# A change to a kernel

A Trainium2 kernel in Tile. Each change is traced through the code before it is run; then its result is given, and at the end why.

## The inputs

From the reference program:

~~~python
D_MODEL = 1024
BATCH = 1
SEQ = 256
DEPTH = 1
HG_HEADS = 4
HG_HEAD_K = 128
HG_HEAD_V = 128
HG_KEY = HG_HEADS * HG_HEAD_K
HG_VAL = HG_HEADS * HG_HEAD_V
GLA_HEADS = 4
GLA_HEAD_K = 64
GLA_HEAD_V = 128
GLA_KEY = GLA_HEADS * GLA_HEAD_K
GLA_VAL = GLA_HEADS * GLA_HEAD_V
GLA_GATE_RANK = 16
GLA_GATE_NORMALIZER = 16.0
MIX_WIDTH = HG_VAL + GLA_VAL
IN_SPLITS = (HG_KEY, HG_KEY, HG_VAL, HG_VAL, GLA_KEY, GLA_KEY, GLA_VAL, GLA_GATE_RANK, GLA_VAL)
IN_WIDTH = sum(IN_SPLITS)
CHUNK = 64
PEER_HEADS = 8
PEER_N_KEYS = 128
PEER_N_EXPERTS = PEER_N_KEYS * PEER_N_KEYS
PEER_QUERY_DIM = 256
PEER_HALF = PEER_QUERY_DIM // 2
PEER_TOPK = 16
PEER_BLOCK = 128
EPS = 1e-6
N_BRANCH = 4
BRANCH_W = D_MODEL // 2
DN_HEADS = 4
DN_DK = BRANCH_W // DN_HEADS
DN_DV = BRANCH_W // DN_HEADS
DN_CHUNK = 64
CONV_W = 4
GM_GROUPS = 4
GM_CH = BRANCH_W // GM_GROUPS
GM_CHUNK = 128
SW_HEADS = 8
SW_KV_HEADS = 2
SW_HD = BRANCH_W // SW_HEADS
SW_WINDOW = 128
SW_BLOCK = 128
MEM_LEN = 256
def setup_inputs(seed=0):
    out = dict(first_inputs(seed))
    for name, value in second_inputs(seed + 1).items():
        if name != "x":
            out[name + "_2"] = value
    return out
def setup_inputs(seed=0):
    import zlib
    import numpy as np
    out = dict(_drawn_inputs(seed))
    spreads = {}
    factors = {'hg_lower_logits': 4.292,
     'hg_norm_g': 3.03,
     'gla_norm_g': 2.877,
     'norm_mem_2': 6.334,
     'sinks_2': 120.897,
     'dn_norm_2': 4.532,
     'gm_norm_2': 8.0,
     'spatial_b_2': 5.462,
     'norm2_g': 2.878}
    for name, (base, spread) in spreads.items():
        noise = np.random.default_rng([zlib.crc32(name.encode()), seed]).standard_normal(out[name].shape)
        drawn = base * np.exp(spread * noise) if base else spread * noise
        out[name] = __import__('jax').numpy.asarray(drawn.astype(out[name].dtype))
    for name, factor in factors.items():
        out[name] = (out[name] * factor).astype(out[name].dtype)
    return out
~~~

## The kernel

This version passes the check below. Parts that the changes do not touch are left out, as marked.

~~~python
from contextlib import ExitStack
import numpy as np
import concourse.bass as bass
import concourse.tile as tile
from concourse import mybir
from concourse._compat import with_exitstack
F32 = mybir.dt.float32
F32R = mybir.dt.float32r
BF = mybir.dt.bfloat16
I32 = mybir.dt.int32
U32 = mybir.dt.uint32
AF = mybir.ActivationFunctionType
OP = mybir.AluOpType
AX = mybir.AxisListType
PSUM = bass.MemoryType.PSUM
P = 128
T = 256
NB = T // P
D = 1024
# ... lines 20 to 28 stand in the diff
LEVELS = (1, 2, 4, 8, 16, 32, 64)
C_N1, C_NP, C_NM, C_BG, C_HG, C_CW, C_SB = 0, 8, 16, 24, 26, 34, 82
C_END = 86
# ... lines 32 to 41 stand in the diff
    live = list(gens)
    while live:
        for g in list(live):
            try:
                next(g)
            except StopIteration:
                live.remove(g)
def weave(main, fill, rate):
    due, more, i = 0.0, True, 0
    for waits in main:
        if waits is True:
            next(fill)
            yield
            continue
        due += rate(i) if callable(rate) else rate
        i += 1
        while more and due >= 1.0:
            due -= 1.0
            try:
                next(fill)
            except StopIteration:
                more = False
        yield
    yield from fill
def pace(main, step, fills, gap):
    now, wake = 0.0, {f: 0.0 for f in fills}
    def go(f):
        try:
            r = next(f)
# ... lines 71 to 83 left out
def until(d, *keys):
    for _ in range(10000):
        if all(k in d for k in keys):
            return
        yield True
    raise KeyError(keys)
def chain(*gens):
    for g in gens:
        yield from g
@with_exitstack
def kernel_body(ctx, tc, I, out, dbg=None):
    nc = tc.nc
    dbg = dbg or {}
# ... lines 97 to 102 stand in the diff
    def slot(name, dt=F32):
# ... lines 104 to 114 stand in the diff
        return t.rearrange("p (c n) -> p c n", c=2)
    def load_to(n, queue=nc.sync):
        while state["next"] < min(n, 4 * G_END):
            i = state["next"]
            raw[i] = slot(f"w{i}")
            queue.dma_start(out=raw[i], in_=I["wts"][4 * STREAM[i // 4] + i % 4])
            state["next"] += 1
    def cut(x, hi, lo, eng=None):
        S.copy(hi, x)
        (eng or V).tensor_tensor(out=lo, in0=x, in1=hi.bitcast(F32), op=OP.subtract)
# ... lines 125 to 131 stand in the diff
    def wt(g, c):
        i = 4 * g + c // 2
        load_to(i + 1 + state["depth"])
        cut_to(i + 1 + state["ahead"])
        return chunks(raw[i])[:, c % 2]
    def wt2(g, c):
        wt(g, c)
        return [p[:, c % 2] for p in parts[4 * g + c // 2]]
    xv = I["x"].rearrange("o (b p) d -> p (o b) d", p=P)
    xr = [slot(f"x{b}") for b in range(NB)]
    mats = cpool.tile([P, 4, P], F32, name="mats")
    ident, tri, low, up = [mats[:, i] for i in range(4)]
    chan = cpool.tile([P, C_END], F32, name="chan")
    lvl = cpool.tile([P, 7, P], F32, name="lvl")
    w_low = slot("w_low")
    w_glow, w_gup = w_low[:, :KC * 16].rearrange("p (c n) -> p c n", c=KC), w_low[:16, 512:768]
    rows = cpool.tile([P, R_END], F32, name="rows")
    nc.sync.dma_start(out=xr[0], in_=xv[:, 0])
    nc.sync.dma_start(out=mats, in_=I["mats"])
    nc.sync.dma_start(out=xr[1], in_=xv[:, 1])
    nc.sync.dma_start(out=chan, in_=I["chan"])
    load_to(4)
    nc.sync.dma_start(out=w_glow, in_=I["w_glow"].rearrange("p (c n) -> p c n", c=KC))
    nc.sync.dma_start(out=w_gup, in_=I["gla_w_gate_up"][0])
    load_to(6)
    nc.sync.dma_start(out=rows, in_=I["rows"][:, :R_END].to_broadcast([P, R_END]))
    load_to(8)
    nc.sync.dma_start(out=lvl, in_=I["lvl"])
    def row(i, name, queue=S):
        t = slot(name)
        queue.dma_start(out=t, in_=I["gains"][i:i + 1].to_broadcast([P, D]))
# ... lines 163 to 170 left out
    G.iota(iota16, pattern=[[1, 16]], base=0, channel_multiplier=0, allow_small_or_imprecise_dtypes=True)
    def bank(name, tag="pj"):
        return psum.tile([P, 512], F32, tag=tag, name=name)
    def bank4(name, tag="ps"):
        return bank(name, tag).rearrange("p (a b) -> p a b", b=P)
    def small(name, *shape, dt=F32, bufs=2):
        return work.tile([P, *shape], dt, tag=name, name=name, bufs=bufs)
    def rstd(ss, n, scale, name, eps=EPS):
        t = small(f"rsa{n}", n)
        V.tensor_scalar(t, ss, scale, eps, op0=OP.mult, op1=OP.add)
        r = small(f"rsb{n}", n)
        if state["pool"]:
            G.tensor_tensor(out=r, in0=t, in1=mhalf.to_broadcast([P, n]), op=OP.pow)
            return r
        ri, u = r.bitcast(I32), small(f"rsc{n}", n)
        V.tensor_single_scalar(ri, t.bitcast(I32), 1, op=OP.logical_shift_right)
        V.tensor_scalar(ri, ri, -1.0, float(0x5F3759DF), op0=OP.mult, op1=OP.add)
        for _ in range(3):
            V.scalar_tensor_tensor(u, r, -0.5, r, op0=OP.mult, op1=OP.mult)
            V.tensor_tensor(out=u, in0=u, in1=t, op=OP.mult)
            V.scalar_tensor_tensor(r, u, 1.5, r, op0=OP.add, op1=OP.mult)
        return r
    state["pool"] = True
    def row_rstd(x, width, name, junk=None):
        ss = small("ss", 1)
        j = slot(f"{name}_sq") if junk is None else junk
        S.activation(j[:, :width], x, AF.Square, accum_out=ss)
        return rstd(ss, 1, 1.0 / width, name)
    def rstd2(ss):
        t = small("rst2", 2)
        V.tensor_scalar(t[:, 0:1], ss[:, 0:1], ss[:, 1:2], EPS, op0=OP.add, op1=OP.add)
        G.tensor_tensor(out=t[:, 1:2], in0=t[:, 0:1], in1=mhalf, op=OP.pow)
        return t[:, 1:2]
    def halves_rstd(x, junk, adds, meanwhile=lambda: None):
        ss = small("ssh", 2)
        for nh in range(2):
            s = slice(nh * 512, (nh + 1) * 512)
            adds[nh](s)
            S.activation(junk[:, s], x[:, s], AF.Square, scale=D ** -0.5, accum_out=ss[:, nh:nh + 1])
# ... lines 210 to 212 left out
    def transposed(x, put, n=KC, scale=None):
        for h in range(n // 4):
            pt = bank4("pt")
            for c in range(4):
                cc = 4 * h + c
                if scale is None:
                    TE.transpose(pt[:, c], x[:, cc * P:(cc + 1) * P], ident)
                else:
                    TE.matmul(pt[:, c], x[:, cc * P:(cc + 1) * P], scale, start=True, stop=True)
            yield
            put(h, pt)
        yield
    def put_into(dst):
        def put(h, pt):
            o = dst[:, 4 * h:4 * h + 4]
            if h % 2:
                V.tensor_copy(o, pt)
            else:
                S.copy(o, pt)
        return put
    def gained(o, pt, gain, h):
        V.tensor_tensor(out=o, in0=pt, in1=gain[:, 4 * h:4 * h + 4, None].to_broadcast([P, 4, P]), op=OP.mult)
    def mm3(ps, first, second, start, stop):
        (fh, fl), (sh, sl) = first, second
        TE.matmul(ps, fh, sh, start=start, stop=False)
        TE.matmul(ps, fh, sl, start=False, stop=False)
        TE.matmul(ps, fl, sh, start=False, stop=stop)
    def proj_tok(g, xT, name, n=KC, c0=0, w0=0):
        ps = bank(name)
        for c in range(n):
            x = xT(c0 + c)
            if isinstance(x, tuple):
                mm3(ps, x, wt2(g, w0 + c), c == 0, c == n - 1)
            else:
                TE.matmul(ps, x, wt(g, w0 + c), start=c == 0, stop=c == n - 1)
            if c % 2:
                yield
        return ps
    def proj_chan(ps, g, cb, xT):
        s = slice(cb * P, (cb + 1) * P)
        for c in range(KC):
            x = xT(c)
            if isinstance(x, tuple):
                mm3(ps, [w[:, s] for w in wt2(g, c)], x, c == 0, c == KC - 1)
            else:
                TE.matmul(ps, wt(g, c)[:, s], x, start=c == 0, stop=c == KC - 1)
    def scaled(x, name):
        xs = slot(f"{name}_s")
# ... lines 261 to 273 stand in the diff
                for c in range(4):
                    S.activation(t[:, c], pt[:, c], AF.Copy, scale=chan[:, C_N1 + 4 * h + c:C_N1 + 4 * h + c + 1])
            cut(t, xh[h][:, :, tb], xl[h][:, :, tb])
        xs = scaled(xr[b], f"n1{b}")
        yield
        yield from transposed(xs, put)
    def xT_all(c):
        return xh[c // 4][:, c % 4], xl[c // 4][:, c % 4]
    def xT_of(b):
        def f(c):
            return tuple(t[c // 4][:, c % 4, b * P:(b + 1) * P] for t in (xh, xl))
        return f
# ... lines 286 to 288 left out
    gls_ = slot3("gls", 2 * KC, 16, F32R)
    gls = gls_[:, :KC], gls_[:, KC:]
    def bounds():
        V.tensor_tensor(out=lb[:, 0], in0=l0, in1=l1, op=OP.max)
        V.tensor_tensor(out=lb[:, 1], in0=l0, in1=lb[:, 0], op=OP.subtract)
        V.tensor_tensor(out=lb[:, 2], in0=l1, in1=lb[:, 0], op=OP.subtract)
        S.activation(lb[:, 1:3], lb[:, 1:3], AF.Exp)
        V.tensor_tensor(out=lb[:, 3], in0=lb[:, 1], in1=lb[:, 2], op=OP.add)
        V.reciprocal(lb[:, 4], lb[:, 3])
        V.tensor_tensor(out=fb, in0=lb[:, 2], in1=lb[:, 4], op=OP.mult)
        V.tensor_scalar(fb, fb, 0.5, None, op0=OP.mult)
        V.tensor_tensor(out=fa, in0=lb[:, 1], in1=lb[:, 4], op=OP.mult)
        V.tensor_tensor(out=fa, in0=fa, in1=fb, op=OP.add)
        V.tensor_scalar(nfb, fb, -1.0, None, op0=OP.mult)
        cut(w_glow, gls[0], gls[1])
    q1 = [slot3(f"q1{b}", 6) for b in range(NB)]
    k1 = [slot3(f"k1{b}", 6) for b in range(NB)]
    f1 = [slot3(f"f1{b}", 6) for b in range(NB)]
    v1 = [slot3(f"v1{b}", 8) for b in range(NB)]
    og = [slot3(f"og{b}", 8) for b in range(NB)]
    def chan_pair(g, hh, name):
        ps = bank(name)
        for j in range(2):
            proj_chan(ps[:, j * T:(j + 1) * T], g, 2 * hh + j, xT_all)
        return ps
    def by_block(ap, b):
        return ap.rearrange("p (j b t) -> p j b t", j=2, b=NB)[:, :, b]
    def front_chan():
        two = psum.tile([P, 2, 512], F32, tag="acc", bufs=1, name="hf")
        pss = [bank("hf"), bank("hf"), two[:, 0], two[:, 1]]
        for c in range(KC):
            for cb in range(4):
                mm3(pss[cb][:, :T], [w[:, cb * P:(cb + 1) * P] for w in wt2(G_IN, c)], xT_all(c), c == 0, c == KC - 1)
        for h in range(4):
            th = small("th", 512)[:, :T]
            S.activation(th, pss[h][:, :T], AF.Tanh, scale=0.5)
            for b in range(NB):
                t = th[:, b * P:(b + 1) * P]
# ... lines 327 to 333 stand in the diff
        glow = slot("glow")[:16, :T]
        V.tensor_copy(glow, ps[:16, :T])
        for hh in range(2):
            ps = chan_pair(G_IN + 1, hh, "hq")
            th = small("th", 512)
            S.activation(th, ps, AF.Tanh, scale=0.5)
            ph = slot("ph")[:, :512]
            S.activation(ph, ps, AF.Copy, scale=0.5)
            for b in range(NB):
                V.scalar_tensor_tensor(q1[b][:, 2 * hh:2 * hh + 2], by_block(th, b), 1.0, by_block(ph, b),
                                       op0=OP.add, op1=OP.mult)
            if hh == 0:
                pz = bank("gz")
                for j in range(2):
                    TE.matmul(pz[:, j * T:(j + 1) * T], w_gup[:, j * P:(j + 1) * P], glow, start=True, stop=True)
                za, zm = small("th", 512), slot("zm")[:, :512]
                for j in range(2):
                    bg = chan[:, C_BG + j:C_BG + j + 1]
                    s = slice(j * T, (j + 1) * T)
                    S.activation(za[:, s], pz[:, s], AF.Abs, bias=bg)
                    V.tensor_scalar(zm[:, s], pz[:, s], bg, 0.0, op0=OP.add, op1=OP.min)
                S.activation(za, za, AF.Exp, scale=-1.0)
                S.activation(za, za, AF.Ln, bias=one)
                V.tensor_tensor(out=zm, in0=zm, in1=za, op=OP.subtract)
                for b in range(NB):
                    S.activation(f1[b][:, 4:6], by_block(zm, b), AF.Exp, scale=1.0 / 16.0)
            yield
        ps = chan_pair(G_IN + 2, 0, "gq")
        for b in range(NB):
            S.activation(q1[b][:, 4:6], by_block(ps, b), AF.Copy, scale=64.0 ** -0.5)
        yield
        ps = chan_pair(G_IN + 2, 1, "gk")
        for b in range(NB):
            S.copy(k1[b][:, 4:6], by_block(ps, b))
        yield
    def gate_tok(dst, ps, gain):
        th = small("th", 512)
        S.activation(th, ps, AF.Tanh, scale=0.5)
# ... lines 372 to 390 stand in the diff
        return (h, 0, P) if h < 4 else (4 + (h - 4) // 2, 64 * (h % 2), 64 * (h % 2) + 64)
    def halves(t, m):
        v = t.rearrange("p a (n two m) -> p a n two m", two=2, m=m)
        return v[:, :, :, 0], v[:, :, :, 1]
    mx = {}
    def mixer_levels(b, lag):
# ... lines 397 to 400 left out
        fill = G if b == 0 else V
# ... lines 402 to 404 left out
        todo = []
        def scores(level, kt, qt):
            m = LEVELS[level - 1] if level else 0
            for i0, hs in ((0, (0, 1, 2, 3)), (4, (4, 6)), (6, (5, 7))):
# ... lines 409 to 421 left out
                todo.append((level, o, mask, ps))
        def place():
            for level, o, m, ps in todo:
# ... lines 425 to 428 left out
            todo.clear()
        scores(0, k, q)
        yield
        for m in LEVELS:
            sh = [P, 6, P // (2 * m), m]
            (p0, p1), (s0, _) = halves(pfx, m), halves(sfx, m)
# ... lines 435 to 440 left out
            for _ in range(lag):
# ... lines 442 to 447 left out
        if b + 1 < NB:
# ... lines 449 to 453 left out
    def mixer_state(b):
        _, ql, kl = mx[b]
        for g0, g1 in ((0, 4), (4, 6)):
            pt = bank4("kst_p")
            for t in range(g0, g1):
                TE.transpose(pt[:, t - g0], kl[:, t], ident)
# ... lines 460 to 473 left out
    def mixer_out(b):
        sc, ql, _ = mx[b]
        mix = slot("mix")
        ss = small("ss8", 8)
        pos = []
        for g in range(2):
            po = bank4("o1")
            pos.append(po)
# ... lines 482 to 489 left out
        for g, po in enumerate(pos):
            sq = small("th", 512).rearrange("p (a b) -> p a b", a=4)
            S.activation(sq, po, AF.Square)
            V.tensor_reduce(out=ss[:, 4 * g:4 * g + 4], in_=sq, axis=AX.X, op=OP.add)
            if b == 0:
                rs.append(rstd(ss[:, 4 * g:4 * g + 4], 4, 1.0 / P, "on"))
                if g == 0:
                    V.tensor_tensor(out=mixes[g], in0=po, in1=og[b][:, 0:4], op=OP.mult)
# ... lines 498 to 500 left out
        for g, (m, r) in enumerate(zip(mixes, rs)):
            if b or g:
                V.tensor_tensor(out=m, in0=pos[g], in1=og[b][:, 4 * g:4 * g + 4], op=OP.mult)
# ... lines 504 to 507 left out
        def put(h, pt):
            cut(pt, *[t[:, 4 * h:4 * h + 4] for t in mixT])
        yield from transposed(mix, put_into(mixT) if b else put)
        for nh in range(2):
            ps = yield from proj_tok(G_OUT + nh, lambda c: mixT[:, c] if b else tuple(t[:, c] for t in mixT), "wo")
            o = xr[b][:, nh * 512:(nh + 1) * 512]
            V.tensor_tensor(out=o, in0=ps, in1=o, op=OP.add)
            if b == 0:
                if nh == 0:
# ... lines 517 to 523 stand in the diff
    gw = [cpool.tile([P, 8, 16], F32, name=f"gw{b}") for b in range(NB)]
    act = cpool.tile([P, 8, 16], F32, name="act")
    hn, hnT, rowt, score = {}, {}, {}, {}
    def load_keys():
        rowt["n2"] = row(0, "row_n2")
        sk = [slot3(f"skT{i}", 8) for i in range(2)]
        for i in range(2):
            S.dma_start(out=sk[i], in_=I["skT"][:, i * 1024:(i + 1) * 1024].rearrange("p (h n) -> p h n", h=8))
        rowt["sk"] = sk
    def peer_norm(b):
        if b:
            hn[b] = slot(f"hn{b}")
            r = row_rstd(xr[b], D, "n2", hn[b])
            V.scalar_tensor_tensor(hn[b], xr[b], r, rowt["n2"], op0=OP.mult, op1=OP.mult)
        else:
            r = rstd2(score["ss"])
            for s in (slice(0, 512), slice(512, D)):
                V.scalar_tensor_tensor(hn[b][:, s], xr[b][:, s], r, rowt["n2"][:, s], op0=OP.mult, op1=OP.mult)
        hnT[b] = slot3(f"hnT{b}", 8)
        yield
        yield from transposed(hn[b], put_into(hnT[b]))
    def top8(src, vals, idxs, i):
        o = slice(8 * i, 8 * i + 8)
        if i:
            V.match_replace(out=src, in_to_replace=vals[:, 0:8], in_values=src, imm_value=-3.0e38)
        V.max(out=vals[:, o], in_=src)
        V.max_index(idxs[:, o], vals[:, o], src)
    def peer_scores(b, h):
        if b and (b, h // 4) not in score:
            score[b, h // 4] = slot3(f"score{h // 4}", 8)
# ... lines 554 to 560 stand in the diff
        yield
        psc = bank4("psc")
        for j in range(2):
            k = 2 * h + j
            TE.matmul(psc[:, j], qT[:, j], rowt["sk"][k // 8][:, k % 8], start=True, stop=True)
        s = score[b, h // 4][:, 2 * (h % 4):2 * (h % 4) + 2] if b else small("sc2", 2, P)
# ... lines 567 to 569 left out
    def first_scores():
        ps = [bank("pq"), bank("pq")]
        qT = [small("qT", 2, P)[:, j] for j in range(2)]
        for j in range(2):
            proj_chan(ps[j][:, :P], G_Q, j, lambda c: hnT[0][:, c])
        psc = [bank("psc", "ps")[:, :P] for j in range(2)]
# ... lines 576 to 579 left out
    routed = {}
    def peer_select(b, h):
        yield from until(score, (b, "of", h))
        s = score[b, "of", h]
        tv, ti = small("tv", 2, 16), small("ti", 2, 16, dt=U32)
# ... lines 585 to 588 left out
        cand = small("cand", 16, 16, bufs=1)
        best, pos = small("best", 16), small("pos", 16, dt=U32)
        V.tensor_tensor(out=cand, in0=tv[:, 0, :, None].to_broadcast([P, 16, 16]),
                        in1=tv[:, 1, None, :].to_broadcast([P, 16, 16]), op=OP.add)
        flat = cand.rearrange("p a b -> p (a b)")
        tif = small("tif", 2, 16, dt=BF)
        def places(c0, c1):
            n, c = c1 - c0, slice(c0, c1)
            pa = small("pa", 2, 16, dt=U32)[:, :, :n]
            V.tensor_single_scalar(pa[:, 0], pos[:, c], 4, op=OP.logical_shift_right)
            V.tensor_single_scalar(pa[:, 1], pos[:, c], 15, op=OP.bitwise_and)
            paf = small("paf", 2, 16, dt=BF)[:, :, :n]
            V.tensor_copy(paf, pa)
            sel = small("sel", 2, 16)[:, :, :n]
            oh = small("oh", 2, 16, 16, bufs=1, dt=BF)[:, :, :n]
# ... lines 604 to 606 left out
            V.tensor_reduce(out=sel, in_=oh, axis=AX.X, op=OP.add)
            V.scalar_tensor_tensor(idx[b][:, h, c], sel[:, 0], 128.0, sel[:, 1], op0=OP.mult, op1=OP.add)
# ... lines 609 to 615 left out
        nm, es, ex = small("nm", 1), small("es", 1), small("ex", 16)
        S.activation(nm, best[:, 0:1], AF.Copy, scale=-1.0)
        S.activation(ex, best, AF.Exp, bias=nm, accum_out=es)
        places(8 if first else 0, 16)
        routed[b, h] = True
        yield
        V.reciprocal(es, es)
# ... lines 623 to 674 stand in the diff
                    if s == 9:
                        routed["gu"] = True
                if h == 7 and s == 15 and b + 1 < NB:
# ... lines 678 to 683 stand in the diff
            V.tensor_tensor(out=x[:, s], in0=x[:, s], in1=a.rearrange("p a n -> p (a n)")[:, s], op=OP.add)
        def scale(s):
            V.scalar_tensor_tensor(x[:, s], x[:, s], r, nf[:, s], op0=OP.mult, op1=OP.mult)
        r = halves_rstd(x, junk, (add, add))
        cut_to(4 * Z_GV + 1, G)
# ... lines 689 to 696 stand in the diff
        hh2[b] = slot3(f"hh{b}", 8, P, F32R), slot3(f"hl{b}", 8, P, F32R)
        def put(h, pt):
# ... lines 699 to 705 stand in the diff
        yield
        V.scalar_tensor_tensor(xr[b], xr[b], r, rowt["nf"], op0=OP.mult, op1=OP.mult)
        dump("x2", xr[b], lambda d: d[b * P:(b + 1) * P])
        yield
    mk, mv = {}, {}
    def memory():
        memT = []
        for b in range(NB):
            t = slot(f"mem{b}")
            S.dma_start(out=t, in_=I["mem"].rearrange("o (b p) d -> p (o b) d", p=P)[:, b])
            memT.append(slot3(f"memT{b}", 8))
            def put(h, pt):
                gained(memT[b][:, 4 * h:4 * h + 4], pt, chan[:, C_NM:C_NM + 8], h)
            ts = scaled(t, f"nm{b}")
            yield
            yield from transposed(ts, put)
        mk[0] = slot3("mk", 4, T)
        for b in range(NB):
            ps = bank("mk")
            for j in range(4):
                proj_chan(ps[:, j * P:(j + 1) * P], G_MEM, j, lambda c: memT[b][:, c])
# ... lines 727 to 729 left out
        for b in range(NB):
            ps = yield from proj_tok(G_MEM + 1, lambda c: memT[b][:, c], "mv")
# ... lines 732 to 735 left out
    def pre2(b):
        hT[b] = slot3(f"hT{b}", 8)
        def put(h, pt):
            s = slice(4 * h, 4 * h + 4)
            gained(hT[b][:, s], pt, chan[:, C_NP:C_NP + 8], h)
        xs = scaled(xr[b], f"np{b}")
        yield
        yield from transposed(xs, put)
    def pre2_cut(b):
        hh2[b] = slot3(f"hh{b}", 8, P, F32R), slot3(f"hl{b}", 8, P, F32R)
        cut(hT[b], *hh2[b])
# ... lines 747 to 751 left out
    def qkv(b):
        qkvT = []
        for g in range(3):
            ps = bank("qkv")
            for cb in range(4):
                proj_chan(ps[:, cb * P:(cb + 1) * P], G_QKV + b * AGAIN + g, cb, h_of(b))
                yield
            yield
            raw_ = slot("qkvr")[:, :4 * (P + 3)].rearrange("p (a b) -> p a b", a=4)
# ... lines 761 to 765 left out
            if b + 1 < NB:
# ... lines 767 to 769 left out
            for cb in range(4):
                cw = chan[:, C_CW + 4 * (4 * g + cb):C_CW + 4 * (4 * g + cb) + 4]
                S.activation(dst[:, cb], raw_[:, cb, 0:P], AF.Copy, scale=cw[:, 0:1])
                for tap in range(1, 4):
                    V.scalar_tensor_tensor(dst[:, cb], raw_[:, cb, tap:tap + P], cw[:, tap:tap + 1],
                                           dst[:, cb], op0=OP.mult, op1=OP.add)
                if cb % 2:
                    yield
            th = small("th", 512).rearrange("p (a b) -> p a b", b=P)
            S.activation(th, dst, AF.Tanh, scale=0.5)
            V.scalar_tensor_tensor(dst, th, 1.0, dst, op0=OP.add, op1=OP.mult)
            qkvT.append(dst)
# ... lines 782 to 785 left out
        ps = bank("swk")
# ... lines 787 to 800 left out
        ps = bank(name)
# ... lines 802 to 826 left out
        V.tensor_tensor(out=z, in0=ba[:, 4:8], in1=rows[:, R_DT:R_DT + 4], op=OP.add)
        V.scalar_tensor_tensor(g, z, -1.0, z, op0=OP.mult, op1=OP.min)
        S.activation(g, g, AF.Exp)
        S.activation(g, g, AF.Ln, bias=one)
# ... lines 831 to 834 left out
        V.scalar_tensor_tensor(g, z, 0.0, g, op0=OP.max, op1=OP.add)
        V.scalar_tensor_tensor(g, g, -1.0, nea, op0=OP.mult, op1=OP.mult)
        V.tensor_scalar(beta, beta, 0.5, 0.5, op0=OP.mult, op1=OP.add)
        yield
        ps = bank4("gc")
# ... lines 840 to 846 left out
        V.tensor_tensor(out=ekd, in0=ps[:, 0, 4:8], in1=gc, op=OP.subtract)
        S.activation(egc, gc, AF.Exp)
        S.activation(ekd, ekd, AF.Exp)
        V.tensor_scalar(hb, beta, 0.5, None, op0=OP.mult)
# ... lines 851 to 856 left out
        S.activation(dL, dL, AF.Exp, scale=-1.0)
        yield
        V.scalar_tensor_tensor(nbe, beta, -1.0, egc, op0=OP.mult, op1=OP.mult)
        V.tensor_tensor(out=dT, in0=dT, in1=tri[:, None, :].to_broadcast([P, 4, P]), op=OP.mult)
        V.tensor_tensor(out=dL, in0=dL, in1=low[:, None, :].to_broadcast([P, 4, P]), op=OP.mult)
        return beta, egc, ekd, nbe, hb, dT, dL
    st = {}
    def deltanet(b):
# ... lines 865 to 867 left out
        X = slot3("X", 8)
# ... lines 869 to 871 left out
        ps = bank4("l2p")
# ... lines 873 to 897 left out
        pq = bank4("kq")
# ... lines 899 to 901 left out
        V.tensor_tensor(out=dT, in0=pq, in1=dT, op=OP.mult)
# ... lines 903 to 912 left out
        V.tensor_tensor(out=X[:, 4:8], in0=idb, in1=Lm, op=OP.subtract)
# ... lines 914 to 922 left out
        for i in range(2, 8):
# ... lines 924 to 934 left out
            lo, hi = [h_[:, 0:4] for h_ in halves(X, LEVELS[i - 1])][0], [h_[:, 4:8] for h_ in halves(X, LEVELS[i - 1])][1]
# ... lines 936 to 982 left out
        V.tensor_reduce(out=ss, in_=o[:, 4:8], axis=AX.X, op=OP.add)
# ... lines 984 to 1006 left out
    def branch_T(n, b, z=None):
# ... lines 1008 to 1010 left out
            V.tensor_tensor(out=y, in0=y, in1=B2[z, "of", b], op=OP.mult)
# ... lines 1012 to 1015 left out
        def put(h, pt):
            cut(pt, *parts_)
        yield from transposed(y, put, n=4)
# ... lines 1019 to 1035 left out
        ps = bank4("sp")
# ... lines 1037 to 1066 left out
        V.tensor_reduce(out=m, in_=sc, axis=AX.X, op=OP.max)
        V.scalar_tensor_tensor(m, m, sc_, sk, op0=OP.mult, op1=OP.max)
        V.tensor_scalar(nm, m, -1.0, None, op0=OP.mult)
        V.tensor_tensor(out=es, in0=sk, in1=m, op=OP.subtract)
# ... lines 1071 to 1076 left out
        V.tensor_tensor(out=su, in0=su, in1=es, op=OP.add)
# ... lines 1078 to 1102 left out
        V.tensor_tensor(out=y.rearrange("p (h d) -> p h d", h=8), in0=po.rearrange("p (h d) -> p h d", h=8),
                        in1=su[:, :, None].to_broadcast([P, 8, 64]), op=OP.mult)
        B2["y", UP_C, b] = y
        yield
    def memory_attn(b):
# ... lines 1108 to 1134 left out
        po = bank4("mo")
# ... lines 1136 to 1140 left out
        y = slot(f"ym{b}")[:, :512]
        V.tensor_tensor(out=y.rearrange("p (h d) -> p h d", h=4), in0=po,
                        in1=su[:, :, None].to_broadcast([P, 4, P]), op=OP.mult)
# ... lines 1144 to 1146 left out
    def gate_proj(n):
        for b in range(NB):
            gates[b, n] = slot(f"gate{b}{n}")
        for nh in range(2):
            for b in range(NB):
                ps = yield from proj_tok(G_GATE + 3 * n + nh, h2_of(b), "gate")
                S.activation(gates[b, n][:, nh * 512:(nh + 1) * 512], ps, AF.Tanh, scale=0.5)
                yield
    mg = {}
    def merge(n):
        order = [(nh, b) for nh in range(2) for b in range(NB)] if n < 3 else [
            (nh, b) for b in range(NB) for nh in range(2)]
        for nh, b in order:
            yield from until(yT, (b, n))
            ps = yield from proj_tok(G_GATE + 3 * n + 2, lambda c: (yT[b, n][0][:, c], yT[b, n][1][:, c]), "up", n=4, w0=4 * nh)
            s = slice(nh * 512, (nh + 1) * 512)
            gt = gates[b, n][:, s]
            if n == 0:
                if nh == 0:
                    mg[b] = slot(f"mg{b}")
                V.scalar_tensor_tensor(mg[b][:, s], gt, 1.0, ps, op0=OP.add, op1=OP.mult)
            else:
                V.scalar_tensor_tensor(gt, gt, 1.0, ps, op0=OP.add, op1=OP.mult)
                V.tensor_tensor(out=mg[b][:, s], in0=mg[b][:, s], in1=gt, op=OP.add)
            yield
    fin = {}
    def finish_T(b):
        fin[b] = slot3(f"mh{b}", 8, P, F32R), slot3(f"ml{b}", 8, P, F32R)
        def put(h, pt):
            hi, lo = [t[:, 4 * h:4 * h + 4] for t in fin[b]]
            S.activation(hi, pt, AF.Copy, scale=0.5)
            V.scalar_tensor_tensor(lo, pt, 0.5, hi.bitcast(F32), op0=OP.mult, op1=OP.subtract)
        yield from transposed(mg[b], put)
    def finish(b):
        mh, ml = fin[b]
        o = slot(f"o{b}")
        ss = small("ssh", 2)
        for nh in range(2):
            ps = yield from proj_tok(G_O2 + nh, lambda c: (mh[:, c], ml[:, c]), "o2")
            S.activation(small("th", 512), ps, AF.Square, scale=D ** -0.5, accum_out=ss[:, nh:nh + 1])
            if nh:
                r = rstd2(ss)
            s = slice(nh * 512, (nh + 1) * 512)
            V.tensor_tensor(out=o[:, s], in0=ps, in1=rowt["np"][:, s], op=OP.mult)
            yield
        for nh in range(2):
            s = slice(nh * 512, (nh + 1) * 512)
            V.scalar_tensor_tensor(o[:, s], o[:, s], r, xr[b][:, s], op0=OP.mult, op1=OP.add)
            nc.sync.dma_start(out=out[0][b * P:(b + 1) * P, s], in_=o[:, s])
        yield
    def both(f, *a, **k):
        for b in range(NB):
            yield from f(*a, b, **k)
    n0, n1 = norm1(0), norm1(1)
    for g, n in ((n0, 0), (n1, 0), (n0, 0), (n1, 1), (n0, 1), (n1, 2), (n0, 3), (n1, 4)):
        next(g, None)
        cut_to(n)
    run(n0, n1)
    bounds()
    state.update(ahead=3, share=3)
    run(front_chan())
# ... lines 1208 to 1235 stand in the diff
    def block2_consts():
        rowt["nf"] = row(1, "row_nf")
        wsm = [slot3(f"wsm{i}", 3, 264) for i in range(3)]
        for c in range(KC):
            S.dma_start(out=wsm[c // 3][:, c % 3], in_=I["w_small"][:, c * 264:(c + 1) * 264])
        B2["w_small"] = wsm
# ... lines 1242 to 1245 left out
        S.dma_start(out=swT, in_=I["swT"].rearrange("p (g t) -> p g t", g=4))
        V.tensor_tensor(out=swT, in0=swT, in1=tri[:, None, :].to_broadcast([P, 4, P]), op=OP.mult)
        B2["swT"] = swT
    def routes():
        for h in range(1, 8):
            if h == 4:
                state["scored"] = True
            yield from peer_scores(0, h)
            yield from peer_select(0, h)
# ... lines 1255 to 1261 stand in the diff
        for h in range(8):
            yield from until(score, (0, "of", h))
            yield from peer_scores(1, h)
        yield from step(block2_consts)
        state["depth"] = 4
        yield from memory()
        yield from until(routed, ("out", 0))
        yield from pre2(0)
        yield from small_proj(0)
        yield from qkv(0)
        yield from q_proj(G_SWQ, "swq", 0)
        yield from q_proj(G_XMQ, "xmq", 0)
        state["depth"] = 0
        yield from deltanet(0)
        yield from sliding(0)
        yield from memory_attn(0)
        pre2_cut(0)
        yield from until(routed, "gu")
        yield
        for i in range(4):
            cut_to(4 * Z_GU + 1 + i)
            yield
    def rate_routes(i):
        return 1.0 if i < 11 else 0.31
    def rate_shadow(i):
        return 0.0 if state["left"] <= LAST else 1.0 if i < 14 else 0.3 if i < 75 else 0.5 if i < 500 else 1.0
    run(weave(weave(peer(), routes(), rate_routes), shadow(), rate_shadow))
    state["pool"] = True
    rowt["gm"] = slot("row_gm")[:, :512]
    state["share"] = SHARE
    state["ahead"] = -1
    lo, sp = last_out(1), chain(spatial_u(Z_GU, "gmu", [0]), spatial_u(Z_GV, "gmv", [0]))
    next(lo)
    for _ in range(4):
        next(sp)
    next(lo)
    for _ in range(2):
        next(sp)
    run(lo, sp)
    state.update(depth=4, ahead=3)
    run(spatial_u(Z_GU, "gmu", [1]))
    run(spatial_u(Z_GV, "gmv", [1]))
    def tail_main():
        yield from small_proj(1)
        yield from qkv(1)
        yield from q_proj(G_SWQ, "swq", 1)
        yield from q_proj(G_XMQ, "xmq", 1)
        yield from z_silu(Z_GZ, "zgm")
        yield from z_silu(Z_SW, "zsw")
        yield from z_silu(Z_XM, "zxm")
        yield from z_silu(Z_DN, "zdn", gain=rows[:, R_DN:R_DN + P])
# ... lines 1313 to 1317 left out
        for waits in merge(3):
            yield waits
            i += waits is not True
            if i > 6:
                next(turned, None)
# ... lines 1323 to 1325 left out
        yield from both(branch_T, UP_C, z="zsw")
        yield from memory_attn(1)
        yield from both(branch_T, UP_M, z="zxm")
# ... lines 1329 to 1333 left out
        yield from both(branch_T, UP_A, z="zdn")
    rowt["np"] = row(2, "row_np", nc.sync)
    nc.sync.dma_start(out=rowt["gm"], in_=I["rows"][:, R_GM:R_GM + 512].to_broadcast([P, 512]))
    pace(tail_main(), 1.4, (tail_delta(), tail_spatial(0), tail_spatial(1), tail_rest()), 2.2)
    run(finish(0), finish_T(1))
    run(finish(1))
def pack(inputs):
    a = {k: np.asarray(v) for k, v in inputs.items()}
    f = np.float32
    def tiles(w):
# ... lines 1344 to 1348 left out
    o = np.concatenate([[0], np.cumsum([512, 512, 512, 512, 256, 256, 512, 16, 512])])
    hq, hf, hi, hg, gq, gk, gv, gl, gg = [w[:, o[i]:o[i + 1]] for i in range(9)]
    o = np.concatenate([[0], np.cumsum([1536, 512, 4, 4, 1024, 512, 512, 128, 128, 512, 512, 512, 4096])])
    dq, dz, db, da, guv, gz, sq, sk, sv, sz, xq, xz, gt = [w2[:, o[i]:o[i + 1]] for i in range(13)]
    main = np.concatenate([hf, hq, gq, gk, hi, gv, hg, gg], 1)
    wq = a["peer_w_q"][0]
    sq = sq.reshape(D, 2, 4, 64).transpose(0, 2, 1, 3).reshape(D, 512)
    main2 = np.concatenate([dq, sq, xq, guv, gz, sz, xz, dz], 1)
    up = a["w_up_2"][0]
    wts = [tiles(main), tiles(a["w_out"][0]), tiles(wq), tiles(a["w_mem_kv_2"][0]), tiles(main2)]
    for n in (1, 2, 3, 0):
        wts += [tiles(gt[:, 1024 * n:1024 * (n + 1)]), tiles(up[n])]
    wts += [tiles(a["w_out_2"][0])]
    def kmajor(m):
        k, n = m.shape
        return np.ascontiguousarray(m.reshape(k // P, P, n).transpose(1, 0, 2).reshape(P, -1))
    def cols(v):
        return v.reshape(-1, P).T
    chan = np.concatenate([
# ... lines 1368 to 1371 left out
    rows = np.concatenate([a["hg_norm_g"][0], a["gla_norm_g"][0], a["dn_norm_2"][0], a["a_log_2"][0],
                           a["dt_bias_2"][0], a["sinks_2"][0], a["gm_norm_2"][0]])[None]
    gains = np.stack([a["norm2_g"][0], a["norm_f_g"], a["norm_post_2"][0]])
    i = np.arange(P)
    eye = np.eye(P, dtype=f)
    tri = (i[:, None] <= i[None, :]).astype(f)
    low = (i[:, None] > i[None, :]).astype(f)
    mats = np.stack([eye, tri, low, low.T], 1)
    x = i[:, None] ^ i[None, :]
    lv = [(x >= m) & (x < 2 * m) & (i[:, None] < i[None, :]) for m in LEVELS]
    lvl = np.stack(lv, 1).astype(f)
    skT = a["peer_sub_keys"][0].reshape(16, P, P).transpose(2, 0, 1).reshape(P, 16 * P)
    swT = a["spatial_w_2"][0].transpose(2, 0, 1).reshape(P, 4 * P)
# ... lines 1385 to 1398 stand in the diff
        aps[name] = nc.dram_tensor(f"in_{name}_dram", v.shape, mybir.dt.from_np(v.dtype),
                                   kind="ExternalInput").ap()
    out = nc.dram_tensor("out_0_dram", (1, T, D), F32, kind="ExternalOutput").ap()
    with tile.TileContext(nc) as tc:
        kernel_body(tc, aps, out)
    r = _run(nc, [arrays], core_ids=[0])
    return r.results[0]["out_0_dram"]
~~~

## The check

Each version is built for the chip and then run in the instruction-level simulator with its race detector on. The run must end, and the outputs must be finite and agree with the reference within bounds. A version can fail by a data race, a semaphore race, a deadlock, NaN or inf, wrong values, a read of memory that it has not written, or a refusal by the build. The simulator fills memory that was never written with NaN and refuses most reads of bytes that still belong to an earlier tile. Tile gives a tile its slot at its first write; tiles of one tag take their slots in the order in which the code first writes them, while other ready work may be reordered; a deadlock over slots is found when the kernel is built. The race detector takes semaphore waits and drains, with what follows from them, as order. Queue order serves between TensorE's matmuls and transposes, except in the row-tile case below; on another engine it does not order a compute instruction's write after an earlier compute instruction's read, whatever the distance. It also counts as data races, when nothing orders them, two engines on one PSUM bank and 32-partition quadrant, reads included; two matmuls from different row tiles of one tiling mode into one bank and quadrant; and two Pool instructions in which different Q7 cores both read or both write the same 16 partitions, the cores being counted from each operand's start partition. A wait on an engine's compute instruction covers its earlier compute instructions. Most reads of SBUF or PSUM bytes last written under another tensor's name are refused, padding included.

## Change 1, to the kernel above

~~~diff
--- before.py
+++ after.py
@@ -20,9 +20,9 @@
 KC = D // P
 EPS = 1e-6
 NEG = -1.0e30
-AHEAD = 5
-LAG = 12
-N_SLOT = 45
+AHEAD = 3
+LAG = 2
+N_SLOT, N_PAIR = 34, 7
 ZW = 7.0
 SHARE, AH, LAST = 2, 2, 4
 SC_OF = (0, 1, 2, 3, 4, 6, 5, 7)
@@ -32,10 +32,10 @@
 R_HN, R_GN, R_DN, R_AL, R_DT, R_SK = 0, 128, 256, 384, 388, 392
 R_END = R_GM = 400
 M_ID, M_TRI, M_LOW, M_UP = 0, 1, 2, 3
-(G_IN, G_V, G_G, G_OUT, G_Q, G_V2, G_MEM, G_QKV, G_SWQ, G_XMQ, Z_GU, Z_GV, G_AGAIN, Z_GZ, Z_SW, Z_XM, Z_DN, G_GATE,
- G_O2, G_END) = (0, 3, 5, 7, 9, 10, 15, 17, 20, 21, 22, 23, 24, 29, 30, 31, 32, 33, 45, 47)
+(G_IN, G_V, G_G, G_OUT, G_Q, G_MEM, G_QKV, G_SWQ, G_XMQ, Z_GU, Z_GV, G_AGAIN, Z_GZ, Z_SW, Z_XM, Z_DN, G_GATE,
+ G_O2, G_END) = (0, 3, 5, 7, 9, 13, 15, 18, 19, 20, 21, 22, 27, 28, 29, 30, 31, 43, 45)
 AGAIN = G_AGAIN - G_QKV
-STREAM = (*range(10), 3, 4, *range(10, 22), *range(15, 20), *range(22, 40))
+STREAM = (*range(22), *range(15, 20), *range(22, 40))
 SPLIT = ((G_IN, G_Q), (Z_GU, G_AGAIN), (Z_GZ, G_END))
 UP_B, UP_C, UP_M, UP_A = 0, 1, 2, 3
 def run(*gens):
@@ -97,6 +97,7 @@
     V, S, G, TE = nc.vector, nc.scalar, nc.gpsimd, nc.tensor
     cpool = ctx.enter_context(tc.tile_pool(name="consts", bufs=1))
     big = ctx.enter_context(tc.tile_pool(name="big", bufs=N_SLOT))
+    pairs = ctx.enter_context(tc.tile_pool(name="pairs", bufs=N_PAIR))
     work = ctx.enter_context(tc.tile_pool(name="work", bufs=2))
     psum = ctx.enter_context(tc.tile_pool(name="psum", bufs=3, space=PSUM))
     ctx.enter_context(tc.manual_schedule())
@@ -104,11 +105,13 @@
         return big.tile([P, 1024], dt, tag="slot", name=name)
     def slot3(name, n, w=P, dt=F32):
         return slot(name, dt)[:, :n * w].rearrange("p (a b) -> p a b", b=w)
+    def pair(name, dt=F32):
+        return pairs.tile([P, 2048], dt, tag="pair", name=name)
     def dump(name, ap, view):
         if name in dbg:
             nc.sync.dma_start(out=view(dbg[name]), in_=ap)
     raw, parts = {}, {}
-    state = {"next": 0, "cut": 0, "depth": 8, "ahead": 8, "share": 2}
+    state = {"next": 0, "cut": 0, "depth": 8, "ahead": N_PAIR - 2, "share": 2}
     def is_split(i):
         return any(4 * a <= i < 4 * b for a, b in SPLIT)
     def chunks(t):
@@ -125,7 +128,8 @@
     def cut_to(n, eng=None):
         for i in range(state["cut"], min(n, state["next"])):
             if is_split(i):
-                hi, lo = slot(f"wh{i}", F32R), slot(f"wl{i}", F32R)
+                wp = pair(f"wp{i}", F32R)
+                hi, lo = wp[:, :1024], wp[:, 1024:]
                 cut(raw[i], hi, lo, eng or (G if state["pool"] and i % state["share"] == 0 else V))
                 parts[i] = chunks(hi), chunks(lo)
         state["cut"] = max(state["cut"], min(n, state["next"]))
@@ -261,13 +265,13 @@
         r = row_rstd(x, D, name, xs)
         V.tensor_scalar(xs, x, r, None, op0=OP.mult)
         return xs
-    xT = [slot3(f"xT{b}", 8) for b in range(NB)]
     xh = [slot3(f"xh{i}", 4, T, F32R) for i in range(2)]
     xl = [slot3(f"xl{i}", 4, T, F32R) for i in range(2)]
     def norm1(b):
         tb = slice(b * P, (b + 1) * P)
+        xT = slot3(f"xT{b}", 8)
         def put(h, pt):
-            t = xT[b][:, 4 * h:4 * h + 4]
+            t = xT[:, 4 * h:4 * h + 4]
             if b == 0:
                 gained(t, pt, chan[:, C_N1:C_N1 + 8], h)
             else:
@@ -327,7 +331,7 @@
                 V.tensor_scalar(f1[b][:, h], t, fb[:, h:h + 1], fa[:, h:h + 1], op0=OP.mult, op1=OP.add)
                 V.tensor_scalar(k1[b][:, h], t, nfb[:, h:h + 1], fb[:, h:h + 1], op0=OP.mult, op1=OP.add)
         yield
-        state["ahead"] = 8
+        state["ahead"] = N_PAIR - 2
         ps = bank("glow")
         for c in range(KC):
             mm3(ps[:16, :T], [w[:, c] for w in gls], xT_all(c), c == 0, c == KC - 1)
@@ -372,19 +376,23 @@
         V.scalar_tensor_tensor(th, th, 1.0, ps, op0=OP.add, op1=OP.mult)
         V.tensor_tensor(out=dst, in0=th.rearrange("p (h d) -> p h d", h=4),
                         in1=gain[:, None, :].to_broadcast([P, 4, P]), op=OP.mult)
-    def front_v(b):
-        for half in range(2):
-            if b == 0:
-                ps = yield from proj_tok(G_V + half, xT_of(b), "v")
-            else:
-                ps = yield from proj_tok(G_V2 + half, lambda c: xT[b][:, c], "v")
+    def front_both(g, put):
+        ps = [bank("vg") for _ in range(NB)]
+        for c in range(KC):
+            w = wt2(g, c)
+            for b in range(NB):
+                mm3(ps[b], xT_of(b)(c), w, c == 0, c == KC - 1)
+            yield
+        for b in range(NB):
+            put(b, ps[b])
+        yield
+    def front_v(half):
+        def put(b, ps):
             S.copy(v1[b][:, 4 * half:4 * half + 4], ps.rearrange("p (h d) -> p h d", h=4))
-            yield
-    def front_gate(b):
-        for half in range(2):
-            ps = yield from proj_tok(G_G + half, (lambda c: xT[b][:, c]) if b else xT_of(b), "g")
-            gate_tok(og[b][:, 4 * half:4 * half + 4], ps, rows[:, (R_HN, R_GN)[half]:(R_HN, R_GN)[half] + P])
-            yield
+        yield from front_both(G_V + half, put)
+    def front_gate(half):
+        gain = rows[:, (R_HN, R_GN)[half]:(R_HN, R_GN)[half] + P]
+        yield from front_both(G_G + half, lambda b, ps: gate_tok(og[b][:, 4 * half:4 * half + 4], ps, gain))
     s1 = slot3("s1", 8)
     G.memset(s1[:, 4:8], 0.0)
     def head_rows(h):
@@ -517,7 +525,7 @@
                     hn[b], score["ss"] = slot("hn0"), small("ssh", 2)
                 S.activation(hn[b][:, nh * 512:(nh + 1) * 512], o, AF.Square, scale=D ** -0.5,
                              accum_out=score["ss"][:, nh:nh + 1])
-                load_to(4 * G_Q + 6 + 6 * nh)
+                load_to(4 * G_Q + 4 + 2 * nh)
             yield
         dump("h1", xr[b], lambda d: d[b * P:(b + 1) * P])
     idx = [cpool.tile([P, 8, 16], I32, name=f"idx{b}") for b in range(NB)]
@@ -554,7 +562,7 @@
         pq = bank("pq")
         for j in range(2):
             g, cb = divmod(2 * h + j, 4)
-            proj_chan(pq[:, j * P:(j + 1) * P], G_Q + g + 2 * (g > 0), cb, lambda c: hnT[b][:, c])
+            proj_chan(pq[:, j * P:(j + 1) * P], G_Q + g, cb, lambda c: hnT[b][:, c])
             yield
         qT = small("qT", 2, P)
         S.copy(qT, pq[:, :2 * P].rearrange("p (j t) -> p j t", j=2))
@@ -623,52 +631,47 @@
         V.tensor_scalar(gw[b][:, h], ex, es, None, op0=OP.mult)
         routed[b, h, "w"] = True
         yield
-    def gather(table, b, h, s):
-        t = slot(table)
-        G.indirect_dma_start(out=t, out_offset=None, in_=I[table][0],
+    def gather(b, h, s):
+        t = pair("uv")
+        G.indirect_dma_start(out=t, out_offset=None, in_=I["peer_uv"],
                              in_offset=bass.IndirectOffsetOnAxis(ap=idx[b][:, h, s:s + 1], axis=0))
         return t
     acc = {}
     def peer():
         slots = [(b, h, s) for b in range(NB) for h in range(8) for s in range(16)]
-        todo = []
-        for n in range(len(slots) + LAG):
-            if n < len(slots):
-                todo.append(("u", *slots[n]))
-            if n >= LAG:
-                todo.append(("v", *slots[n - LAG]))
-        tiles = {}
-        tiles = {}
-        for i in range(len(todo) + AHEAD):
-            state["left"] = len(todo) + AHEAD - i
-            if i < len(todo):
-                k, b, h, s = todo[i]
-                if k == "u":
-                    yield from until(routed, (b, h))
-                tiles[i] = gather("peer_" + k, b, h, s)
-            if i < AHEAD:
-                continue
-            k, b, h, s = todo[i - AHEAD]
-            t = tiles.pop(i - AHEAD)
-            if k == "u":
+        n = len(slots)
+        tiles, wv = {}, {}
+        for i in range(n + AHEAD + LAG):
+            state["left"] = 2 * (n + AHEAD + LAG - i)
+            if i < n:
+                yield from until(routed, slots[i][:2])
+                tiles[i] = gather(*slots[i])
+            yield
+            j = i - AHEAD
+            if 0 <= j < n:
+                b, h, s = slots[j]
+                t = tiles[j][:, :D]
                 V.scalar_tensor_tensor(t, t, 1.0, hn[b], op0=OP.mult, op1=OP.mult,
                                        accum_out=act[:, h, s:s + 1])
-                if s % 8 == 7:
-                    yield from until(routed, (b, h, "w"))
-                    sl = slice(s - 7, s + 1)
-                    ge = small("ge", 8)
-                    S.activation(ge, act[:, h, sl], AF.Gelu)
-                    V.tensor_tensor(out=gw[b][:, h, sl], in0=gw[b][:, h, sl], in1=ge, op=OP.mult)
-            else:
+                yield from until(routed, (b, h, "w"))
+                ge = small("ge", 1)
+                wv[j] = small("wv", 1, bufs=4)
+                S.activation(ge, act[:, h, s:s + 1], AF.Gelu)
+                S.activation(wv[j], ge, AF.Copy, scale=gw[b][:, h, s:s + 1])
+                if not on_dve(*slots[j]):
+                    dg[j] = small("dg", P, bufs=3)
+                    S.activation(dg[j], ident, AF.Copy, scale=wv[j])
+            j -= LAG
+            if j >= 0:
+                b, h, s = slots[j]
+                t = tiles.pop(j)[:, D:]
                 if h == 0 and s == 0:
                     acc[b] = psum.tile([P, 2, 512], F32, tag="acc", bufs=1, name=f"acc{b}")
-                if b == NB - 1 and h == 7 and s >= 8 and s % 2 == 0:
-                    V.scalar_tensor_tensor(xr[b], t, gw[b][:, h, s:s + 1], xr[b], op0=OP.mult, op1=OP.add)
+                if on_dve(*slots[j]):
+                    V.scalar_tensor_tensor(xr[b], t, wv[j], xr[b], op0=OP.mult, op1=OP.add)
                 else:
-                    dg = small("dg", P, bufs=3)
-                    S.activation(dg, ident, AF.Copy, scale=gw[b][:, h, s:s + 1])
                     for nh in range(2):
-                        TE.matmul(acc[b][:, nh], dg, t[:, nh * 512:(nh + 1) * 512],
+                        TE.matmul(acc[b][:, nh], dg[j], t[:, nh * 512:(nh + 1) * 512],
                                   start=h == 0 and s == 0, stop=h == 7 and s == 15)
                 if b == NB - 1 and h == 7 and 8 <= s < 12:
                     load_to(4 * Z_GU + 2 * (s - 7), S)
@@ -678,6 +681,9 @@
                     run(peer_out(b))
                     routed["out", b] = True
             yield
+    dg = {}
+    def on_dve(b, h, s):
+        return b == NB - 1 and h == 7 and s >= 8 and s % 2 == 0
     def last_out(b):
         x, junk, a, nf = xr[b], hn[b], acc[b], rowt["nf"]
         def add(s):
@@ -689,8 +695,8 @@
         yield
         r2 = halves_rstd(x, junk, (scale, scale), lambda: cut_to(4 * Z_GV + 2, V))
         dump("x2", x, lambda d: d[b * P:(b + 1) * P])
-        dg = small("dg", P, bufs=3)
-        V.tensor_scalar(dg, ident, r2, None, op0=OP.mult)
+        dr = small("dg", P, bufs=3)
+        V.tensor_scalar(dr, ident, r2, None, op0=OP.mult)
         cut_to(4 * Z_GV + 4, G)
         yield
         hT[b] = slot3(f"hT{b}", 8)
@@ -699,7 +705,7 @@
             s = slice(4 * h, 4 * h + 4)
             gained(hT[b][:, s], pt, chan[:, C_NP:C_NP + 8], h)
             cut(hT[b][:, s], *[t[:, s] for t in hh2[b]])
-        yield from transposed(x, put, scale=dg)
+        yield from transposed(x, put, scale=dr)
     def peer_out(b):
         V.tensor_tensor(out=xr[b], in0=xr[b], in1=acc[b].rearrange("p a n -> p (a n)"), op=OP.add)
         r = row_rstd(xr[b], D, "nf")
@@ -1208,28 +1214,16 @@
     half_gains = rows[:, :R_AL].rearrange("p (a b) -> p a b", b=P)
     V.tensor_scalar(half_gains, half_gains, 0.5, None, op0=OP.mult)
     state.update(depth=7, ahead=3)
-    run(weave(chain(front_v(0), front_gate(0)), mixer_levels(0, 2), 1.0))
+    run(weave(chain(front_v(0), front_v(1), front_gate(0), front_gate(1)), mixer_levels(0, 2), 0.5))
     state["depth"] = 0
     load_to(4 * G_Q + 2)
     load_keys()
-    def front_rest():
-        yield from front_gate(1)
-        yield from front_v(1)
-    rest = front_rest()
-    def after(g, n, k):
-        for h, m in ((g, n), (rest, k)):
-            for _ in range(m):
-                next(h, None)
-    mo, pn = mixer_out(0), peer_norm(0)
-    after(mo, 2, 2)
-    run(mo)
-    load_to(53)
-    after(pn, 1, 2)
-    run(pn)
+    run(mixer_out(0))
+    load_to(4 * G_Q + 8)
+    run(peer_norm(0))
     first_scores()
     run(peer_select(0, 0), mixer_state(0))
-    load_to(54)
-    state["pool"] = False
+    state.update(pool=False, ahead=0)
     def step(f, *a):
         f(*a)
         yield
@@ -1255,7 +1249,6 @@
         for h in range(8):
             yield from peer_select(1, h)
     def shadow():
-        yield from rest
         yield from mixer_levels(1, 1)
         yield from mixer_out(1)
         yield from peer_norm(1)
@@ -1385,14 +1378,14 @@
     r = {
         "x": a["x"], "mats": mats, "chan": chan, "rows": rows, "gains": gains, "lvl": lvl, "wts": np.concatenate(wts),
         "w_glow": kmajor(gl), "gla_w_gate_up": a["gla_w_gate_up"], "skT": skT, "swT": swT,
-        "peer_u": a["peer_u"], "peer_v": a["peer_v"], "mem": a["mem_2"],
+        "peer_uv": np.concatenate([a["peer_u"][0], a["peer_v"][0]], 1), "mem": a["mem_2"],
         "w_small": kmajor(np.concatenate([sk, sv, db, da], 1)),
     }
     return {k: np.ascontiguousarray(v) for k, v in r.items()}
 def kernel(**inputs):
     import concourse.bacc as _bacc
     from concourse.bass_utils import run_bass_kernel_spmd as _run
-    nc = _bacc.Bacc("TRN2", target_bir_lowering=False, num_devices=1)
+    nc = _bacc.Bacc("TRN2", target_bir_lowering=False, num_devices=1, dynamic_dma_scratch_size=4096)
     arrays, aps = {}, {}
     for name, v in pack(inputs).items():
         arrays[f"in_{name}_dram"] = v
~~~

### Trace

1. The diff, in order.
   - Constants: AHEAD 3, LAG 2, `N_SLOT, N_PAIR = 34, 7`.
   - Group numbers and STREAM: G_V2 and the second copy of groups 3 and 4 go.
   - A new pool `pairs`: 7 tiles `[P, 2048]`, tag `pair`. `ahead` starts at 5.
   - `cut_to`: the two `slot` tiles become halves of one pair.
   - `norm1`: xT is local.
   - `front_chan`: ahead 5.
   - `front_v`/`front_gate`: both blocks share each weight, using two `pj` banks.
   - `mixer_out` and `peer_scores`: load counts and the Q index.
   - `gather`/`peer`: one 8 KiB row `peer_uv`; new `wv`, `ge`, `dg` tiles.
   - `last_out`: `dg` renamed `dr`.
   - Driver: `rest` is gone, `ahead=0` in the peer phase.
   - `pack`/`kernel`: `peer_uv`, and a DMA scratch of 4096.

2. Do the group numbers agree with STREAM? `range(22)` + 5 + 18 = 45 = G_END. Z_GU is 20, Z_GV 21, G_AGAIN 22. `AGAIN` = 22-15 = 7, and entries 22 to 26 repeat 15 to 19 (QKV 3, SWQ, XMQ). G_Q is 9 to 12, so `G_Q + g` with g 0 to 3 is right. The numbers close.

3. Space. Before: 45 x 4096 = 184320 bytes. After: 34 x 4096 + 7 x 8192 = 139264 + 57344 = 196608, up 12288. The Trainium skill gives 16 KiB as the descriptor scratch; 4096 returns 12288. Net zero, apart from `wv`, four one-column tiles. The whole total cannot be formed from the printed lines.

4. `peer`. At trip i=0, gather 0 is written. At i=3, j=0: V writes `tiles[0][:, :D]` and `act`, and S writes `ge`, `wv[0]` and `dg[0]`. At i=5, j=0 after `j -= LAG`: TE reads `tiles[0][:, D:]`. Six pairs are live at most (0 to 5). `dg` has 3 buffers: at i=5 dg[0], dg[1] and dg[2] are live, so it fits. `wv` has 4, with 3 live. `on_dve` and `dg` are bound before the generator first runs. `gw` is read after `until(routed, (b, h, "w"))`, which follows its write. The row is u then v, matching `concatenate([...], 1)`. On the last trip i=260, j=255 closes the group with `stop`, s=15 being odd and so on TE. This part closes.

5. The accumulate path: for b=1, h=7, s = 8, 10, 12, 14, V adds `t*wv` into `xr[b]`, and `dg[j]` is skipped for the same j. The two conditions are one function, so no missing key.

6. `front_both`: two `vg` banks with `pj` at 3 buffers, each its own tile. Groups start at c=0 and stop at c=7 in separate banks, so `first_mm` cannot clear a partner's bits. All products are split on `xh`/`xl`, written by both `norm1` calls. The local xT is read only by `cut` in `put`. Closes.

7. Pair tag, front. In `chan_pair(G_IN + 1, 0)` with ahead 5, wt2 at i=6 calls `cut_to(12)`, so pair 11 is wanted while 4 to 10 are live, pair 4 being reread for three more column blocks. Does this lock? The reads that free pair 4 are the `hq` matmuls of both halves; these need pairs 4 to 7, already cut, and banks released by earlier ACT and V work (`hf`, `glow`). The `gz` matmuls between them need `glow`, copied earlier on V. TE can therefore run to the end of the second `hq` without the blocked ACT copy. The wait is long but not circular.

8. Pair tag, tail. `state.update(depth=4, ahead=3)`: a gate group read for two blocks holds 4 pairs plus 3 ahead = 7, exactly the pool. That loop closes.

9. Pair tag between the two: Z_GU and Z_GV. SPLIT has `(Z_GU, G_AGAIN)`, so groups 20 and 21 are both split, 4 pairs each, indices 80 to 87. The shadow runs `cut_to(4 * Z_GU + 1 + i)` for i 0 to 3: pairs 80 to 83. By then the gathers are ending: `routed["gu"]` is set at j=249, i=254, with tiles 250 to 254 left and each trip freeing one; wp tiles arrive at most about one a trip, so the total stays within 7.

10. Then `last_out(1)`: `cut_to(4 * Z_GV + 1, G)` makes pair 84, `cut_to(4 * Z_GV + 2, V)` pair 85, and `cut_to(4 * Z_GV + 4, G)` pairs 86 and 87. The raw weights are there: `load_to(4 * Z_GU + 2 * (s - 7), S)` at s=11 reaches 88. Live pairs if none is released: 80 to 87 = 8, against `N_PAIR` = 7. Formerly these were 16 of 45 slots.

11. Can pair 80 be released before pair 87 is written? The calls are `spatial_u(Z_GU, "gmu", [0])`, `spatial_u(Z_GV, "gmv", [0])`, then, after `run(lo, sp)`, `run(spatial_u(Z_GU, "gmu", [1]))`. The body of `spatial_u` stands in left-out lines; its arguments name the same group for block 1, and STREAM has no second Z_GU (step 2). With `hh2` tuples, `proj_tok` goes through `wt2` and `parts[80..83]`. So 80 to 83 have block-1 readers after all of `run(lo, sp)`.

12. Does the wait close a cycle, unlike step 7? Pair 87's first write is `S.copy(hi, x)` on ACT. It needs a pair freed by block 1's gmu matmuls. Those need `hh2[1]`, made in the same `last_out` after that copy, by `cut`, whose `S.copy` queues on ACT behind the blocked one. The Trainium skill states ScalarE's queue is strict FIFO. TE has the same tie: `gmv [0]` at c=6 and 7 reads pair 87 and stands before `gmu [1]` on TE, and the skill has matmuls in program order. In code order the cycle is closed twice. Only a scheduler that moved both the ACT copies and the block-1 matmuls forward could escape, and the kernel enters `tc.manual_schedule()`.

13. Remaining places. `ahead=0` in the peer phase touches only unsplit groups until Z_GU. The gather's offset is one index per partition into 2048-wide rows, matching the tile. `dr` takes the `dg` tag's next buffer after TE has finished with the old ones. Nothing found.

14. Weighing: data flow, indices, banks and small tags hold. The fault met first is eight split weight pairs needed together from seven buffers, with the release behind the blocked copy on both ACT and TE. The forecast is a slot deadlock; the doubt is the unseen body of `spatial_u` and any reordering.

Verdict before the run: it deadlocks (chance of passing: 22 in 100).

### Result

The version deadlocked.

~~~text
DeadlockException: Deadlock detected!
Tile wp87_6934 (needed by I-6935, InstTensorCopy from kernel.py::126) is waiting for a slot of tag 'pair' of pool 'pairs' (bufs=7); all of that tag's slots are held by wp80_6827, wp81_6840, wp82_6843, wp83_6859, wp84_6889, wp85_6926, wp86_6931.
If the tiles on a line above must be live at the same time, raise bufs= for their tag or give some of them another tag.
  line 1395, in kernel: with tile.TileContext(nc) as tc:
~~~

## Trying a fix

Steps 10 to 12 found this: wp87 needs a pair while wp80 to wp86 hold all 7, with wp80 awaiting gmu for block 1. The same slip recurs at G_O2: finish(0) needs pairs 172 to 179 while finish(1) still has to read 172.

~~~diff
--- before.py
+++ after.py
@@ -698,5 +698,5 @@
         dr = small("dg", P, bufs=3)
         V.tensor_scalar(dr, ident, r2, None, op0=OP.mult)
-        cut_to(4 * Z_GV + 4, G)
+        cut_to(4 * Z_GV + 3, G)
         yield
         hT[b] = slot3(f"hT{b}", 8)
@@ -1291,7 +1291,9 @@
     for _ in range(2):
         next(sp)
-    run(lo, sp)
-    state.update(depth=4, ahead=3)
+    run(lo)
+    state["ahead"] = 3
     run(spatial_u(Z_GU, "gmu", [1]))
+    run(sp)
+    state["depth"] = 4
     run(spatial_u(Z_GV, "gmv", [1]))
     def tail_main():
@@ -1329,6 +1331,6 @@
     nc.sync.dma_start(out=rowt["gm"], in_=I["rows"][:, R_GM:R_GM + 512].to_broadcast([P, 512]))
     pace(tail_main(), 1.4, (tail_delta(), tail_spatial(0), tail_spatial(1), tail_rest()), 2.2)
-    run(finish(0), finish_T(1))
-    run(finish(1))
+    run(finish_T(1))
+    run(finish(0), finish(1))
 def pack(inputs):
     a = {k: np.asarray(v) for k, v in inputs.items()}
~~~

Index 87 is now cut only after block 1's gmu matmuls have read pair 80, and loads stay as late as before. Both finish generators share each G_O2 pair in step, using two of three pj banks and two buffers each of ssh and rst2. The risks are the unseen body of spatial_u, its paused generator, the extra live slot o1, and another fault in the tail that this deadlock hid. A pass looks more likely than not. Chance of passing: 66 in 100.

The patched version passed the check.

The run bears out the order: with gmu for block 1 read before pair 87 is made, the build found no slot lock. The patch cures the fault, though it was not run on a chip. It keeps seven pairs but no longer weaves what is left of `sp` with the rest of `last_out`, nor `finish(0)` with `finish_T(1)`. The G_O2 hunk was not tested alone, and the readers inside `spatial_u` were inferred.

## Why change 1 failed

The rule comes from the build: a tile waits at its first write until a slot of its tag is free, and under `tc.manual_schedule()` that release may not depend on work queued behind the blocked write. Before the change these halves were 16 tiles out of 45 of tag `slot`, so rereading Z_GU for block 1 left room for Z_GV.

On a chip. The build stops while the instructions are being ordered, so no program exists and nothing reaches a chip.

The trace in hindsight. The forecast was right, with the right cause; steps 10 to 12 decided it.

Step 13 is false in "Remaining places" with "Nothing found". `finish(0)` and `finish(1)` each read both groups of G_O2, 43 and 44: eight split pairs again, a likely second lock that no run showed alone. The patched version runs the two in step, so each pair is read for both blocks before the next pair is read.

Step 9 is false in "at most about one a trip" and in "the total stays within 7". `peer` yields twice a trip and `rate_shadow` gives 1.0 from its step 500, so two cuts can fall in one trip, and gather 255 still comes after i=254. In code order tiles 251 to 255 can stand with pairs 80 to 82, which is eight. Yet the matmuls that free tile 251 do not wait for the new cut, so this closes no cycle; the patched version keeps these lines and passed.

Step 11 rested on the left-out `spatial_u` for its readers. The result settles the doubt in step 14 about reordering: none escaped.

To carry over. When split weights move to a small pool of their own, count for each group pair read again by a second block (here Z_GU with Z_GV, and the two groups of G_O2) the tiles live before the last read, and compare with the tag's bufs.
